# A change to a kernel

A Trainium2 kernel in raw Bass. Each change is traced through the code before it is run; then its result is given, and at the end why.

## The inputs

From the reference program:

~~~python
D_MODEL = 1024
BATCH = 1
SEQ = 256
DEPTH = 2
CHUNK = 64
N_MIXERS = 2
N_CONV_LAYERS = (DEPTH + 1) // 2
N_MLA_LAYERS = DEPTH // 2
CONV_WIDTH = 31
MLA_HEADS = 8
MLA_NOPE = 128
MLA_ROPE = 64
MLA_V = 128
MLA_Q_RANK = 384
MLA_KV_RANK = 256
ROPE_THETA = 10000.0
Q_BLOCK = 128
PEER_HEADS = 8
PEER_N_KEYS = 128
PEER_N_EXPERTS = PEER_N_KEYS * PEER_N_KEYS
PEER_D_QUERY = 256
PEER_TOPK = 16
PEER_TOKEN_BLOCK = 128
LN_EPS = 1e-5
RMS_EPS = 1e-6
DEEPNORM_ALPHA = (2 * DEPTH) ** 0.25
DEEPNORM_BETA = (8 * DEPTH) ** -0.25
kernel_name = 'hybrid_conv_mla_peer_deepnorm'
_drawn_inputs = setup_inputs
def setup_inputs(seed: int = 0) -> dict:
    key = jax.random.key(seed)
    ks = jax.random.split(key, 32)
    f32 = jnp.float32
    D, L, Lc, Lm = D_MODEL, DEPTH, N_CONV_LAYERS, N_MLA_LAYERS
    nrm = lambda k, shape, s: jax.random.normal(k, shape, f32) * s
    gain = lambda k, shape: 1.0 + 0.02 * jax.random.normal(k, shape, f32)
    x = jax.random.normal(ks[0], (BATCH, SEQ, D), f32)
    offsets = jax.random.randint(ks[1], (BATCH, 1), 0, 4096, dtype=jnp.int32)
    positions = offsets + jnp.arange(SEQ, dtype=jnp.int32)[None, :]
    return {
        'x': x,
        'positions': positions,
        'conv_w_in': nrm(ks[2], (Lc, D, 2 * D), D ** -0.5),
        'conv_b_in': nrm(ks[3], (Lc, 2 * D), 0.02),
        'conv_w_dw': nrm(ks[4], (Lc, CONV_WIDTH, D), CONV_WIDTH ** -0.5),
        'conv_b_dw': nrm(ks[5], (Lc, D), 0.02),
        'conv_ln_g': gain(ks[6], (Lc, D)),
        'conv_ln_b': nrm(ks[7], (Lc, D), 0.02),
        'conv_w_out': nrm(ks[8], (Lc, D, D), D ** -0.5 * DEEPNORM_BETA),
        'conv_b_out': nrm(ks[9], (Lc, D), 0.02),
        'mla_w_in': nrm(ks[10], (Lm, D, MLA_Q_RANK + MLA_KV_RANK + MLA_ROPE), D ** -0.5),
        'mla_q_norm': gain(ks[11], (Lm, MLA_Q_RANK)),
        'mla_kv_norm': gain(ks[12], (Lm, MLA_KV_RANK)),
        'mla_w_uq': nrm(ks[13], (Lm, MLA_Q_RANK, MLA_HEADS * (MLA_NOPE + MLA_ROPE)), MLA_Q_RANK ** -0.5),
        'mla_w_uk': nrm(ks[14], (Lm, MLA_KV_RANK, MLA_HEADS * MLA_NOPE), MLA_KV_RANK ** -0.5),
        'mla_w_uv': nrm(ks[15], (Lm, MLA_KV_RANK, MLA_HEADS * MLA_V), MLA_KV_RANK ** -0.5 * DEEPNORM_BETA),
        'mla_w_out': nrm(ks[16], (Lm, MLA_HEADS * MLA_V, D), (MLA_HEADS * MLA_V) ** -0.5 * DEEPNORM_BETA),
        'peer_w_q': nrm(ks[17], (L, D, PEER_HEADS * PEER_D_QUERY), D ** -0.5),
        'peer_sub_keys': nrm(ks[18], (L, 2, PEER_N_KEYS, PEER_D_QUERY // 2), (PEER_D_QUERY // 2) ** -0.5),
        'peer_u': nrm(ks[19], (L, PEER_N_EXPERTS, D), D ** -0.5),
        'peer_v': nrm(ks[20], (L, PEER_N_EXPERTS, D), DEEPNORM_BETA),
        'ln1_g': gain(ks[21], (L, D)),
        'ln1_b': nrm(ks[22], (L, D), 0.02),
        'ln2_g': gain(ks[23], (L, D)),
        'ln2_b': nrm(ks[24], (L, D), 0.02),
    }
def setup_inputs(seed=0):
    import zlib
    import numpy as np
    out = dict(_drawn_inputs(seed))
    spreads = {}
    factors = {'mla_q_norm': 8.0, 'mla_kv_norm': 8.0}
    for name, (base, spread) in spreads.items():
        noise = np.random.default_rng([zlib.crc32(name.encode()), seed]).standard_normal(out[name].shape)
        drawn = base * np.exp(spread * noise) if base else spread * noise
        out[name] = __import__('jax').numpy.asarray(drawn.astype(out[name].dtype))
    for name, factor in factors.items():
        out[name] = (out[name] * factor).astype(out[name].dtype)
    return out
~~~

## The kernel

This version passes the check below. Parts that the changes do not touch are left out, as marked.

~~~python
from contextlib import ExitStack
import concourse.bass as bass
from concourse import mybir
F32 = mybir.dt.float32
F32R = mybir.dt.float32r
F16 = mybir.dt.float16
I32 = mybir.dt.int32
U32 = mybir.dt.uint32
ACT = mybir.ActivationFunctionType
ALU = mybir.AluOpType
AX = mybir.AxisListType
P = 128
D = 1024
T = 256
HALVES = T // P
KD = D // P
DEPTH = 2
ALPHA = float((2 * DEPTH) ** 0.25)
LN_EPS = 1e-5
RMS_EPS = 1e-6
TAPS = 31
PAD = TAPS - 1
ROW = PAD + T + 2
PE_CHUNKS = (5, 6)
POOL_CHUNK = 7
DIAG_LOADS = 4
DIAG_AT = (4, 7, 10, 13)
ROWS_AT, COPY_AT = 20, 20
LANES = ((0, 1), (2, 3))
SHARED, SHARED_TAPS = 4, 22
AHEAD = 12
GLU_AT = {28: 2, 42: 3, 56: 4, 70: 5, 84: 6, 98: 7}
PRODUCTS = 6
GROUPS = 4
WARM_START, WARM_X, WARM_NORM, WARM_SILU = 10, 4, 16, 7
PER_GROUP = KD // GROUPS
HEADS = 8
NOPE, ROPE = 128, 64
Q_RANK, KV_RANK = 384, 256
KQ, KKV = Q_RANK // P, KV_RANK // P
CHUNK = 64
SCALE = float((NOPE + ROPE) ** -0.5)
MASKED = -1e30
PH = 8
NKEYS = 128
TOPK = 16
HP = 2 * PH
LOWEST = -3.0e38
RING = 3
RAW = 4
BANKS = 4
EARLY = 35
PAIRS = (NKEYS - 1 - EARLY) // 2
CHOSEN_AT = 32
EXP_AT = 24
# ... lines 56 to 62 stand in the diff
SET_ROWS = [PH * TOPK // _groups for _, _groups in SETS]
SET_ENDS = [sum(SET_ROWS[:_i + 1]) for _i in range(len(SETS))]
SET_AT = [P - sum(_n for _n, _ in SETS[:_i + 1]) for _i in range(len(SETS))]
SIDE_GROUPS = sum(_groups for _, _groups in SETS)
SIDE_ROWS = sum(SET_ROWS)
SIDE_BUFS = 5
MINE = 0 if SET_AT[-1] < 64 else 64 if SET_AT[-1] < 96 else 96
# ... lines 70 to 76 stand in the diff
for _d in range(SIDE_ROWS):
    _at = 1 + _d // 2 if _d < FIRST_DOTS else 7 + (_d - FIRST_DOTS) * (PAIRS - 8) // (SIDE_ROWS - FIRST_DOTS)
    DOT_PAIRS.setdefault(_at, []).append(_d)
SECOND_FROM = 8
SIDE_GELU_AT = 2
SIDE_STEP = (115 - SIDE_GELU_AT - 2) / SIDE_ROWS
SIDE_SUMS_AT = {SIDE_GELU_AT + 2 + int(_d * SIDE_STEP): _d for _d in range(SIDE_ROWS)}
GATE_SCALE = 2.0 ** 15
assert EARLY + 2 * PAIRS == NKEYS - 1 and PAIR_OF[-1] < PAIRS
assert len(BATCH_OF) == BATCHES and len(SIDE_SUMS_AT) == SIDE_ROWS
def set_of(d):
    return next(i for i, end in enumerate(SET_ENDS) if d < end)
OUT_EARLY = (12, 15, 19)
OUT_HIGHS = (3, 4, 5, 6, 7, 8, 8, 8)
OUT_LAG, OUT_WHOLE, OUT_TURN = 2, 2, 3
ANGLES_AT = (16, 24, 32, 40)
TRIG_AT = 64
TAIL = 8
COLUMNS = NKEYS - TAIL
FIRST_COLUMNS, LAST_COLUMNS = 2, 3
Y_CHUNKS = 4
STREAM = [("conv_in", 2 * KD), ("conv_out", KD), ("wq0", HP), ("u0", NKEYS), ("v0", NKEYS),
          ("mla_in", KQ + KKV + 1), ("mla_out", KD), ("wq1", HP), ("u1", NKEYS), ("v1", NKEYS)]
FIRST, BLOCKS = {}, {}
_g = 0
for _name, _n in STREAM:
    FIRST[_name], BLOCKS[_name] = _g, _n
    _g += _n
# ... lines 105 to 111 stand in the diff
A_BLOCKS = A_RANK[-1]
LEAD = {"wq0": 4, "mla_in": KQ + KKV + 1, "wq1": 4}
LEAD_COLS = 512
PROJECTED = {"wq0": KD}
PROJECTED["u0"] = PROJECTED["wq0"] + HP - LEAD["wq0"]
PROJECTED["wq1"] = PROJECTED["u0"] + NKEYS
PROJECTED["u1"] = PROJECTED["wq1"] + HP - LEAD["wq1"]
PARTS = 2
PART = KD // PARTS
X_PARTS = 4
X_PART = KD // X_PARTS
SPLITS_BEFORE = [X_PARTS + HALVES * GROUPS + HALVES * PARTS * _n for _n in range(2 * DEPTH - 1)]
C_BIN, C_BDW, C_LNG, C_LNB, C_TAPS = 0, 2 * KD, 3 * KD, 4 * KD, 5 * KD
CONV_COLS = 5 * KD + KD * TAPS
M_FREQ = KQ + KKV
MLA_COLS = KQ + KKV + 1
LN_ROWS = [3, 2, 2, 2]
TURN_AFTER = (4, 2)
GROW_FROM, GROW_EVERY = 64 * T // DT - 2, 8
FAR = {}
def far(name, n, slot):
    FAR[FIRST[name] + n] = slot
for _n, _room in enumerate((91, 99, 107, 44, 52)):
    far("conv_out", RING + _n, _room)
for _n, _room in enumerate((64, 75, 83, 0)):
    far("wq0", _n, _room)
V_FAR = (0, 8, 16, 24, 32, 40, 48, 56)
V_FAR_LATE = 64
for _layer in range(DEPTH):
    _late = [_i for _i in range(GROW_FROM, NKEYS + (LEAD["mla_in"] if _layer == 0 else 0)) if _i not in FULL_V]
    for _n, _i in enumerate(_late):
        _k = _n % (len(V_FAR) + RING)
        if _k < len(V_FAR):
            far(f"v{_layer}", _i, V_FAR[_k])
far("v0", NKEYS + 3, V_FAR_LATE)
for _n, _room in enumerate((74, 82, 90, 12, 100)):
    far("mla_out", RING + _n, _room)
for _n, _room in enumerate((112, 120, 0, 20)):
    far("wq1", _n, _room)
OUT_LOWS_POOL = [FIRST["conv_out"] + _n for _n in (1, 2, 3, 4, 5, 7)]
USED_BEFORE, RING_SLOT = {}, {}
_last = {}
for _c in range(_g):
    if _c in FULL:
        continue
    if _c in FAR:
        _home = ("far", FAR[_c])
    else:
        _home = min(range(RING), key=lambda slot: _last.get(slot, slot - RING))
        RING_SLOT[_c] = _home
    if _home in _last and (_c not in FAR or _last[_home] >= _c - 2 * (len(V_FAR) + RING)):
        USED_BEFORE[_c] = _last[_home] + 1
    _last[_home] = _c
EXTRA = (120, 124)
EXTRA_FROM, EXTRA_TO = 4, (NKEYS + KQ + KKV + 1, NKEYS)
def extra_rooms(c):
    for layer in range(DEPTH):
        if FIRST[f"u{layer}"] + EXTRA_FROM <= c < FIRST[f"v{layer}"] + EXTRA_TO[layer]:
            return EXTRA
    return ()
RAW_SLOT, BEFORE, LANDED, HIGHS, LOWS = {}, {}, {}, {}, {}
_last, _loads, _lows, _highs = {}, {}, {}, 0
for _c in range(_g):
    _slot = min(range(RAW + len(extra_rooms(_c))), key=lambda slot: _last.get(slot, slot - 2 * RAW))
    if _slot in _last:
        BEFORE[_c] = _last[_slot]
    _last[_slot] = _c
    _loads[_slot] = _loads.get(_slot, 0) + 1
    RAW_SLOT[_c], LANDED[_c] = _slot, 16 * _loads[_slot]
    if _c not in FULL:
        _highs += 1
        _lows[_slot] = _lows.get(_slot, 0) + 1
        HIGHS[_c], LOWS[_c] = _highs, _lows[_slot]
SLOTS = 1 + max(RAW_SLOT.values())
def last_high(c):
    n = c - FIRST["v0"] if c < FIRST["mla_in"] else c - FIRST["v1"]
    return min(_g - 1, c + RING + max(0, n - GROW_FROM + 1) // GROW_EVERY)
def a_after(c):
    v0 = FIRST["v0"] if c < FIRST["mla_in"] else FIRST["v1"]
    n = c - v0
    before_last = COLUMNS - LAST_COLUMNS - 1
    if n < before_last:
        blocks = range(n + RING, n + RING + 1)
    elif n == before_last:
        blocks = range(n + RING, n + KD)
    elif n == COLUMNS - 1:
        blocks = range(before_last + KD, NKEYS)
    else:
        blocks = range(0)
    return [v0 + m for m in blocks]
def bank_of(n):
    return (n + RING) % BANKS
def pair_banks(pair):
    first = bank_of(EARLY + 2 * pair)
    return slice(first, first + 2)
def merged_rank(pair):
    return sum(p not in FULL_PAIRS for p in range(pair + 1))
def gated_tokens(pair):
    return BATCH * sum(p <= pair for p in PAIR_OF)
def program(nc, x_rows, x_cols, positions, conv_par, diag, mla_par, ln_par, keys, w_uq, w_uk, w_uv,
            u_rows, blocks, out):
    with ExitStack() as ctx:
        def sb(name, shape, dtype=F32):
            return ctx.enter_context(nc.sbuf_tensor(name, shape, dtype))
        def sem(name):
            return ctx.enter_context(nc.semaphore(name))
        big_at = -(-nc.sbuf_base // 32) * 32
        big = sb("big", [P, NKEYS, T])
        far_homes = nc.alloc_sbuf_tensor_at("far_homes", [P, NKEYS, T], F32R, offset=big_at)
        extra_raw = nc.alloc_sbuf_tensor_at("extra_raw", [P, len(EXTRA), D], F32, offset=big_at + 4 * T * EXTRA[0])
        raw = sb("raw", [P, RAW, D])
        high = sb("high", [P, RING, D], F32R)
        low = sb("low", [P, RING, D], F32R)
        xT_at = -(-nc.sbuf_base // 32) * 32
        xT = sb("xT", [P, KD, 2, T], F32R)
        beside_xT = nc.alloc_sbuf_tensor_at("beside_xT", [P, KD, 2, T], F32, offset=xT_at)
        xT_high, xT_low = xT[:, :, 0, :], xT[:, :, 1, :]
        cross = sb("cross", [P, 2, T])
        x = sb("x", [P, HALVES, D])
        aux = sb("aux", [P, 3 * D])
        ident = sb("ident", [P, P])
        ones = sb("ones", [P, P])
        index2 = sb("index2", [P, BATCHES, 2, BATCH, 2], F16)
        gate2 = sb("gate2", [P, BATCHES, 2, BATCH, 2], F16)
        iota16 = sb("iota16", [P, P], F16)
        warm = sb("warm", [P, 4])
        stats = sb("stats", [P, 64])
        mla_p = sb("mla_p", [P, MLA_COLS])
        picks = sb("picks", [P, 2, SIDE_ROWS])
        side_hid = sb("side_hid", [P, SIDE_ROWS])
        columns = sb("columns", [P, KD, DT])
        x_full = yT = columns
        work = ctx.enter_context(nc.psum_tensor("work", [P, 4, 512], F32))
        y = ctx.enter_context(nc.psum_tensor("y", [P, 4, 512], F32))
        def room(slot, width, dtype=None):
            flat = big[:].rearrange("p b t -> p (b t)")[:, slot * T:slot * T + width]
            return flat if dtype is None else flat.bitcast(dtype)
        hid = room(0, NKEYS * DT).rearrange("p (b t) -> p b t", t=DT)
        side_x = [room(SIDE_ROOM + 4 * n, D) for n in range(len(SETS))]
        side_sum = side_x
        side_rows = [room(SIDE_ROOM + 4 * (len(SETS) + n), D) for n in range(SIDE_BUFS)]
        own_picks = beside_xT[:, 0:4, 0, DT:DT + P // 2].rearrange("p (s h) k -> p s h k", s=2)
        pick_ids = picks[:, 0, :].bitcast(I32)
        selector = [cross[:, 0, n * P:(n + 1) * P] for n in range(len(SETS))]
        iota = room(126, P)
        xT_in = room(0, KD * T).rearrange("p (k t) -> p k t", k=KD)
        conv_p = room(8, CONV_COLS)
        value_gate = room(52, KD * T).rearrange("p (k t) -> p k t", k=KD)
        padded = room(14, KD * ROW).rearrange("p (k t) -> p k t", k=KD)
        conv = room(24, KD * T).rearrange("p (k t) -> p k t", k=KD)
        rows_n = room(32, HALVES * D).rearrange("p (h n) -> p h n", h=HALVES)
        row_stats = room(10, 64)
        diagonals = room(60, len(PE_CHUNKS) * TAPS * P).rearrange("p (c m) -> p c m", m=TAPS * P)
        products = room(0, PRODUCTS * T).rearrange("p (s t) -> p s t", t=T)
        pool_sums = room(40, 2 * T).rearrange("p (s t) -> p s t", s=2)
        keysT = room(73, 2 * NKEYS).rearrange("p (s n) -> p s n", s=2)
        queryT = room(112, HP * T).rearrange("p (j t) -> p j t", j=HP)
        scores = room(96, HALVES * HP * NKEYS).rearrange("p (j n) -> p j n", n=NKEYS)
        top_v = room(80, HALVES * HP * TOPK)
        cand_v = room(84, HALVES * PH * TOPK)
        cand_i = room(85, HALVES * PH * TOPK, U32)
        in_wide, shift, keep = room(86, T, U32), room(87, T, U32), room(88, T, U32)
        rank1_u, rank2_u = room(89, T, U32), room(93, T, U32)
        top_u = room(90, HALVES * HP * TOPK, U32)
        rest = [room(92, NKEYS), room(95, NKEYS)]
        gate_sum = room(94, HALVES * PH)
        gate_inv = room(94, T)[:, P:P + HALVES * PH]
        gate_scaled = room(90, T)
        cands = room(112, HALVES * PH * CANDS).rearrange("p (j c) -> p j c", c=CANDS)
        rank2 = room(42, 2 * T, F16).rearrange("p (s k d) -> p s k d", s=2, d=2)
        ids16 = room(82, T, F16)
        match = room(96, 16 * T, F16).rearrange("p (s k i) -> p s k i", s=2, i=TOPK)
        picked = room(44, 16 * T, F16).rearrange("p (s k i) -> p s k i", s=2, i=TOPK)
        by8 = room(96, 8 * T, F16).rearrange("p (s k i) -> p s k i", s=2, i=8)
        by4 = room(104, 4 * T, F16).rearrange("p (s k i) -> p s k i", s=2, i=4)
        by2 = room(108, 2 * T, F16).rearrange("p (s k i) -> p s k i", s=2, i=2)
        onehots = aux[:].bitcast(F16).rearrange("p (s q n) -> p s q n", s=2, q=3)
        chosen = aux[:, 16 * P:16 * P + 3 * T].rearrange("p (q t) -> p q t", q=3)
        lead_rows = room(60, HALVES * LEAD_COLS).rearrange("p (h n) -> p h n", h=HALVES)
        lat_rows = room(112, HALVES * 3 * T).rearrange("p (h n) -> p h n", h=HALVES)
        lat_sq = room(124, Q_RANK)
        k_rot = room(123, T).rearrange("p (s t) -> p s t", s=1)
        rms_sum, rms_root, rms_inv = (stats[:, 40 + 4 * n:44 + 4 * n] for n in range(3))
        rms_eps = stats[:, 52:53]
        angle, turns, turns_hi, turns_lo = (aux[:, 2 * D + n * T:2 * D + (n + 1) * T] for n in range(4))
        pos_i = turns_lo.bitcast(I32)
        sinT, cosT = angle, turns
        latent_n = room(118, (KQ + KKV) * T).rearrange("p (k t) -> p k t", t=T)
        k_turned = room(27, T).rearrange("p (s t) -> p s t", s=1)
        mask = room(30, 3 * P)
        queries = room(32, 12 * T).rearrange("p (j t) -> p j t", t=T)
        q_turned = room(44, 4 * T).rearrange("p (j t) -> p j t", t=T)
        turn_tmp = room(7, 4 * T).rearrange("p (j t) -> p j t", t=T)
        keys_n = room(50, HEADS * T).rearrange("p (j t) -> p j t", t=T)
        values = room(58, HALVES * D).rearrange("p (h n) -> p h n", n=D)
        probs = room(66, 2 * 3 * P).rearrange("p (s n) -> p s n", s=2)
        probsT = room(69, 2 * 3 * P).rearrange("p (s n) -> p s n", s=2)
        att_st = room(72, 64)
        uq_w = room(74, 12 * KQ * P).rearrange("p (j k c) -> p j k c", k=KQ, c=P)
        uk_w = room(92, HEADS * KKV * P).rearrange("p (j k c) -> p j k c", k=KKV, c=P)
        uv_w = room(100, KKV * D).rearrange("p (k n) -> p k n", n=D)
        k_masked = room(108, 2 * T).rearrange("p (q t) -> p q t", q=2)
        landed = [sem(f"block_landed_{s}") for s in range(SLOTS)]
        high_made = sem("high_made")
        low_made = [sem(f"low_made_{s}") for s in range(SLOTS)]
        x_full_ok = sem("xT_whole_made")
        block_used = sem("block_used")
        emptied = sem("emptied")
        xT_in_ok = [sem(f"xT_input_in_{part}") for part in range(X_PARTS)]
        first_landed = sem("first_half_block_landed")
        second_landed = sem("second_half_block_landed")
        first_high = sem("first_half_block_high")
        second_high = sem("second_half_block_high")
        first_low = sem("first_half_block_low")
        second_low = sem("second_half_block_low")
        diag_in = [sem(f"diagonals_in_{c}") for c in range(len(PE_CHUNKS))]
        conv_par_in = sem("conv_parameters_in")
        keys_in = sem("keys_in")
        x_in = sem("x_in")
        ln_in = [sem(f"ln_rows_in_{n}") for n in range(2 * DEPTH)]
        w_uq_in = sem("query_weights_in")
        w_ukv_in = sem("key_and_value_weights_in")
        mla_par_in = sem("mla_parameters_in")
        consts = sem("constants_made")
        pool_fill = sem("pool_fill")
        a_high = sem("a_high_made")
        a_low = sem("a_low_made")
        x_ready = [sem("x_half_0_normalised"),
                   sem("x_half_1_normalised")]
        x_turned = sem("x_transposed")
        xT_hi_ok = sem("xT_high_made")
        xT_lo_ok = sem("xT_low_made")
        y_half = sem("first_half_combined")
        var_ok = sem("variance_made")
        std_ok = sem("std_made")
        v_step = sem("vector_step")
        glu_ok = sem("glu_made")
        conv_done = sem("conv_done")
        product_ok = sem("tap_products_made")
        pool_step = sem("pool_step")
        pool_conv = sem("conv_on_pool")
        pe_conv = sem("conv_on_tensor_engine")
        pe_conv_ok = sem("conv_on_tensor_engine_copied")
        rows_mm = sem("conv_rows_transposed")
        cvar_ok = sem("conv_variance_made")
        cstd_ok = sem("conv_std_made")
        norm_ok = sem("conv_normalised")
        cols_mm = sem("conv_columns_transposed")
        silu_ok = sem("silu_made")
        score_mm = sem("scores_made")
        score_ok = sem("scores_copied")
# ... lines 363 to 365 left out
        chosen_mm = sem("chosen_transposed")
# ... lines 367 to 404 left out
        picks_in = [sem(f"side_choice_in_{n}") for n in range(len(SETS))]
        side_x_in = [sem(f"side_tokens_in_{n}") for n in range(len(SETS))]
        side_in = [sem(f"side_rows_in_{n}") for n in range(SIDE_BUFS)]
# ... lines 408 to 504 left out
        def _(pool):
# ... lines 506 to 534 left out
            for layer in range(DEPTH):
# ... lines 536 to 541 left out
                def fetch_picks(i, g):
                    n, rows, end_row = SETS[i][0], SET_ROWS[i], SET_ENDS[i]
# ... lines 544 to 547 left out
                def fetch_tokens(i, g):
                    n = SETS[i][0]
                    nc.gpsimd.dma_start(side_x[i][n * g:n * (g + 1)],
                                        x[SET_AT[i]:SET_AT[i] + n, 1, :]).then_inc(side_x_in[i], 16)
                for g in range(SETS[0][1]):
                    fetch_picks(0, g)
                for g in range(SETS[0][1]):
                    fetch_tokens(0, g)
                pool.wait_ge(picks_in[0], 16 * SETS[0][1] * (layer + 1))
                def gather(n):
                    if layer or n >= SIDE_BUFS:
                        pool.wait_ge(side_used, 2 * SIDE_ROWS * layer + max(0, n - SIDE_BUFS + 1))
                    rows, at = (u_rows, n) if n < SIDE_ROWS else (v_rows, n - SIDE_ROWS)
                    nc.gpsimd.indirect_dma_start(
                        out=side_rows[n % SIDE_BUFS], out_offset=None, in_=rows,
                        in_offset=bass.IndirectOffsetOnAxis(ap=pick_ids[:, at:at + 1], axis=0),
                        element_offset=layer * NKEYS * NKEYS * D
                    ).then_inc(side_in[n % SIDE_BUFS], 16)
                for n in range(2 * SIDE_ROWS):
                    gather(n)
                    i, groups = n - SECOND_FROM, SETS[1][1]
# ... lines 569 to 584 left out
        def _(pe):
# ... lines 586 to 843 left out
            for layer in range(DEPTH):
# ... lines 845 to 1007 left out
                for c in range(first, first + FIRST_COLUMNS):
# ... lines 1009 to 1011 left out
                for c in range(first, first + FIRST_COLUMNS):
                    combine_columns(c, (c - first) % KD, range(Y_CHUNKS, KD), c == first).then_inc(block_used, 1)
                last = first + COLUMNS - LAST_COLUMNS
                for c in range(first + FIRST_COLUMNS, last):
                    wait_both(c)
                    combine_columns(c, (c - first) % KD, range(KD), False).then_inc(block_used, 1)
                for c in range(last, first + COLUMNS):
                    wait_both(c)
                for k in range(KD):
                    for c in range(last, first + COLUMNS):
                        columns_wide(c, (c - first) % KD, k, False)
                    for c in range(last, first + COLUMNS):
                        mm = columns_narrow(c, (c - first) % KD, k, c == first + COLUMNS - 1)
                        if k == KD - 1 and c < first + COLUMNS - 1:
# ... lines 1026 to 1031 left out
        def _(act):
# ... lines 1033 to 1163 left out
            for layer in range(DEPTH):
# ... lines 1165 to 1256 left out
                def gelu_pair(pair):
                    n, here = EARLY + 2 * pair, gated_tokens(pair)
                    banks = work[:, pair_banks(pair)]
                    if pair not in FULL_PAIRS:
# ... lines 1261 to 1281 left out
                def place(b):
                    done = EARLY + 2 * PAIR_OF[b]
# ... lines 1284 to 1286 left out
                for pair in range(PAIRS):
                    n = u0 + EARLY + 2 * pair
                    act.wait_ge(block_used, n + 2)
                    if pair not in FULL_PAIRS:
# ... lines 1291 to 1320 left out
                for c in range(v0, end - TAIL):
# ... lines 1322 to 1329 left out
                    if c == end - TAIL - LAST_COLUMNS:
# ... lines 1331 to 1351 left out
        def _(dve):
# ... lines 1353 to 1514 left out
            def gate(layer, b):
                before = batches_before(layer)
                done = EARLY + 2 * PAIR_OF[b]
# ... lines 1518 to 1538 left out
            def rows_of(layer, n):
                loads_of_layer = len(range(n % SIDE_BUFS, 2 * SIDE_ROWS, SIDE_BUFS))
                dve.wait_ge(side_in[n % SIDE_BUFS], 16 * (layer * loads_of_layer + n // SIDE_BUFS + 1))
                return side_rows[n % SIDE_BUFS]
            def side_dot(layer, d):
                rows = rows_of(layer, d)
                if d == 0 or d in SET_ENDS:
                    dve.wait_ge(side_x_in[set_of(d)], 16 * SETS[set_of(d)][1] * (layer + 1))
                V.scalar_tensor_tensor(rows, rows, 1.0, side_x[set_of(d)], ALU.mult, ALU.mult,
                                       accum_out=side_hid[:, d:d + 1]).then_inc(side_used, 1)
            def gate_blocks(layer):
# ... lines 1550 to 1562 left out
                step(V.tensor_scalar(gate_scaled[:, 0:DT], y[:, 1, 0:DT], GATE_SCALE, None, ALU.mult))
                V.tensor_copy(gate2[:, :, 1], by_batch(gate_scaled[:, 0:DT]))
                for s in range(2):
                    step(V.tensor_copy(index2[:, :, s], by_batch(y[:, 0, s * T:s * T + DT])))
                step(V.tensor_tensor(gate2[:, :, 0], by_batch(gate_scaled[:, 0:DT]), gate2[:, :, 1],
# ... lines 1568 to 1572 left out
                for pair in range(PAIRS):
                    n, b = EARLY + 2 * pair, BATCH_OF.get(pair)
                    more = b is not None and b + 2 < BATCHES
                    if pair not in FULL_PAIRS:
# ... lines 1577 to 1591 left out
            def a_lo(layer, n):
                if n in FULL_V:
# ... lines 1594 to 1597 left out
            def combine(layer):
# ... lines 1599 to 1605 left out
                for i, (n, groups) in enumerate(SETS):
# ... lines 1607 to 1623 left out
                for c in range(v0, end - TAIL):
# ... lines 1625 to 1628 left out
                    if c == end - TAIL - LAST_COLUMNS:
# ... lines 1630 to 1998 left out
~~~

## The check

Each version is built for the chip and then run in the instruction-level simulator with its race detector on. The run must end, and the outputs must be finite and agree with the reference within bounds. A version can fail by a data race, a semaphore race, a deadlock, NaN or inf, wrong values, a read of memory that it has not written, or a refusal by the build. The simulator fills memory that was never written with NaN and refuses most reads of bytes that still belong to an earlier tile.

## Change 1, to the kernel above

~~~diff
--- before.py
+++ after.py
@@ -56,7 +56,7 @@
 TALL, WIDE = 4, 4
 CANDS = TALL * TOPK + (TOPK - TALL) * WIDE
 BATCH = 8
-SETS = ((64, 2), (8, 16))
+SETS = ((64, 2), (16, 8))
 SIDE = sum(_n for _n, _ in SETS)
 DT = T - SIDE
 SIDE_ROOM = NKEYS * DT // T
@@ -70,7 +70,7 @@
 BATCHES = DT // BATCH
 PAIR_OF = [_b * (PAIRS - 3) // (BATCHES - 1) for _b in range(BATCHES)]
 BATCH_OF = {_pair: _b for _b, _pair in enumerate(PAIR_OF)}
-FULL_PAIRS = {2, *PAIR_OF}
+FULL_PAIRS = {2, 4, 6, 8, *PAIR_OF}
 MERGED = PAIRS - len(FULL_PAIRS)
 FIRST_DOTS = 12
 DOT_PAIRS = {}
@@ -105,7 +105,7 @@
 def whole(layer, n):
     late = n - EARLY
     return n < EARLY or n == NKEYS - 1 or late // 2 in FULL_PAIRS
-FULL_V = [_n for _n in range(FIRST_COLUMNS, COLUMNS - LAST_COLUMNS) if _n % 7 == 3]
+FULL_V = [_n for _n in range(FIRST_COLUMNS, COLUMNS - LAST_COLUMNS) if _n % 4 == 3]
 FULL = {FIRST[f"u{_layer}"] + _n for _layer in range(DEPTH) for _n in range(NKEYS) if whole(_layer, _n)}
 FULL |= {FIRST[f"v{_layer}"] + _n for _layer in range(DEPTH) for _n in FULL_V}
 A_RANK = [sum(_m not in FULL_V for _m in range(_n + 1)) for _n in range(NKEYS)]
~~~

### Trace

**Step 1. Hunks.**
- `SETS` second entry goes from (8, 16) to (16, 8). This changes `SIDE`, `DT`, `BATCHES`, `SIDE_ROOM`, `SET_ROWS`, `SET_AT`, `GROW_FROM`, the rooms of `side_x` and `side_rows`, and the widths of `columns`, `index2`, `gate2`, `hid`, `picks` and `side_hid`.
- `FULL_PAIRS` gains 4, 6, 8. This changes `FULL`, `MERGED` and the ring homes of the u blocks.
- `FULL_V` takes n % 4 == 3. This changes `FULL`, `A_RANK`, the far rooms and the ring homes.

**Step 2. Derived numbers.** `SIDE` goes 72 to 80 and `DT` 184 to 176. `BATCHES` goes 23 to 22, and 176 = 22·8 is exact. `SET_ROWS` is [64, 16] and `SIDE_ROWS` is 80. `SET_AT` is [64, 48], and `MINE` stays 0. `columns` shrinks by 8·8·4 = 256 bytes. `picks` grows by 64 and `side_hid` by 32, so space does not tighten.

**Step 3. Do the schedule tables stay consistent?** `PAIRS` is 46. `PAIR_OF[b]` = 43b // 21 gives 0, 2, 4, 6, 8, ..., 40, 43, all distinct and below 46. `FULL_PAIRS` is exactly these 22, since the added 2, 4, 6, 8 are already batch pairs. `SIDE_STEP` is 111/80 = 1.3875. Being above 1, it gives 80 distinct keys, the last 4 + 109 = 113. The last dot falls at pair 7 + 67·38 // 68 = 44. Both asserts close.

**Step 4. Semaphore counts of the side rows.** `gather` runs n = 0..159. Each of 5 buffers gets 32 loads per layer, and `rows_of` computes `len(range(n % 5, 160, 5))` = 32. The last trip n = 159 in layer 0 waits 16·32 = 512 on `side_in[4]`, which matches. For n = 5 the wait on `side_used` is 1, the release of row 0. `side_dot` waits 16·`SETS[i][1]`, which for set 1 is now 128. `fetch_tokens` for set 1 writes `side_x[1][16g:16g+16]` with g up to 7, ending at 128. These follow the constants.

**Step 5. Far rooms of the v blocks.** `GROW_FROM` is 16384 // 176 − 2 = 91. The late list is 92, 93, 94, 96, 97, 98, 100, 101, ... Index 7 (block 101) takes rooms 56..64, which covers `hid` blocks up to 93. Even `last_high(97)` = 100 does not yet admit block 101, and `last_high(98)` = 98 + 3 + 1 does, with blocks past 93 consumed. For layer 0, block 131 has index 33 and would take room 0, but the override gives 64..72. That needs `hid` through block 104, long consumed. Blocks 132 and 133 move to rooms 8 and 16. `turn_tmp` (7..11) overlaps room 8, but it is MLA work whose waits are left out. No fault is shown here.

**Step 6. `FULL_V` edges.** It runs 3, 7, ..., 115, and 116 is not in it. In `a_after`, `before_last` = 116 and its branches partition the blocks as before. The counters derive from `A_RANK`. This closes on the printed formulas, while the consumer code `a_lo` is partly left out.

**Step 7. Where do the side buffers now lie?** `SIDE_ROOM` was 92 and is now 128·176 // 256 = 88. `side_x[0]` is rooms 88..92, `side_x[1]` 92..96, and `side_rows` 96..116. The `EXTRA` rooms 120..128 stay clear, and `hid` ends exactly at 88. Which fixed rooms in 88..92 are new neighbours? They are `keep` 88, `rank1_u` 89, `top_u` 90 and `gate_scaled = room(90, T)`. Before, `side_x[0]` began at 92 and `gate_scaled` lay clear of it, inside the last `hid` blocks.

**Step 8. Is `gate_scaled` dead when `side_x[0]` is filled?** In `gate_blocks`, VectorE writes `gate_scaled[:, 0:DT]` from `y[:, 1, 0:DT]`, on all partitions. It then reads it for `gate2[:, :, 1]` and `gate2[:, :, 0]`. Those bytes are elements 512..687 of the 1024-wide `side_x[0]` row. Pool issues `fetch_tokens(0, g)` for both groups right after `fetch_picks(0, g)`, with no wait between those loops. `side_dot(layer, 0)` at pair 1 comes after the gate writes and multiplies by `side_x[0]`. A DMA landing first has its token values overwritten; one landing during the reads damages the gates. Only a Pool wait on the last `gate2` read would separate them. Printed lines show none, and Pool's opening waits (536 to 541) are left out. `own_picks` is a token-partition view separate from the transposed choice in `y`, so side fetching has no evident need for `gate_scaled`.

**Step 9. Older neighbours.** `rest`, `rank2_u`, `gate_sum` and `gate_inv` at 92..96 were already under the side buffers. They belong to routing before the choices exist. `keep`, `rank1_u` and `top_u` look like the same stage. `gate_scaled` alone is used after the choice is transposed.

**Step 10. Weighing.** Counts and tables hold. The moved `side_x[0]` over `gate_scaled` is the serious finding. The forecast is an unordered DMA write against VectorE accesses in room 90, reported as a data race. The remaining doubt is the unseen Pool wait.

Verdict before the run: it fails with a data race (chance of passing: 27 in 100).

### Result

The version failed with a data race.

~~~text
RaceCondition: Single-core race (core 0)
WRITE(big) without proper synchronization with prior op WRITE(big) that updates side_tokens_in_0 to 16, but this WRITE only waited on side_tokens_in_0 >= 0. The prior op is SDMA packets on SWDGE queue 0 (qPoolDynamic) engines 0,1,2,3,4,5,6,7,8,9,10,11,12,13,14,15 (#2 on engine 0).
Prior Instruction I-1737 :  PL DMACopy out=[dt.float32@big_set+22528:[[32768, 64], [1, 1024]]] in=[dt.float32@x_set+132096:[[2048, 64], [1, 1024]]] queue=qPoolDynamic mode=Copy oob_is_err=True cce_op=AluOpType.bypass single_packet=False ant_dge_precooked=False  update:S[side_tokens_in_0]+=16
Current Instruction I-16676 : DVE TensorScalarPtr wait:S[chosen_transposed]>=1 out=[dt.float32@big_set+23040:[[32768, 128], [1, 176]]] in=[dt.float32@y_set+512:[[2048, 128], [1, 176]], 32768] op0=AluOpType.mult reverse0=False op1=AluOpType.bypass reverse1=False apply_transpose=False is_tensor_scalar_addr=False is_scalar_tensor_tensor=False is_tensor_tensor_scan=False negate_second_output=False  update:S[vector_step]++1
~~~

## Trying a fix

Steps 7 and 8 found this fault. The `side_tokens_in_0` DMA writes `big` elements 22528 to 23551, rooms 88 to 92. VectorE's `gate_scaled` write starts at 23040, room 90, having waited only on `chosen_transposed`. Holding `SIDE_ROOM` at 92 separates them.

~~~diff
--- before.py
+++ after.py
@@ -60,5 +60,5 @@
 SIDE = sum(_n for _n, _ in SETS)
 DT = T - SIDE
-SIDE_ROOM = NKEYS * DT // T
+SIDE_ROOM = max(92, NKEYS * DT // T)
 SET_ROWS = [PH * TOPK // _groups for _, _groups in SETS]
 SET_ENDS = [sum(SET_ROWS[:_i + 1]) for _i in range(len(SETS))]
~~~

`side_x` returns to rooms 92 to 100 and `side_rows` to 100 to 120, where the passing version had them, so `gate_scaled` and also `uq_w`, rooms 74 to 92, are clear of them again. Nothing grows and the `EXTRA` rooms stay free. The remaining risk is a fault that this one hid: the moved far rooms of blocks 132 and 133, the larger `GROW_FROM`, or a left-out line with an old count. Chance of passing: 70 in 100.

The patched version passed the check.

The run confirms that, with the side buffers back at rooms 92 to 120, the race is gone and no second fault shows; the patched version was not run on a chip. This cures the fault, since the bytes no longer meet. All of the change's hunks stay. Given up are the four rooms that the smaller `hid` freed. The literal 92 is not tied to `gate_scaled`, and no printed assert keeps `side_rows` below `EXTRA` at room 120.

## Why change 1 failed

A DMA's write and an engine's write to the same bytes need a wait or an explicit drain between them, or separate addresses. Here the address of `side_x` is computed from `DT`, while `gate_scaled = room(90, T)` is fixed. Before the change, `SIDE_ROOM` at 92 kept them apart with no semaphore.

On the chip (not run) the outcome depends on timing. If the copy lands first, elements 512 to 687 of each row are overwritten with gates before `side_dot` reads them; if it lands after the gate write but before the last gate read, the gates are damaged.

The trace in hindsight. The forecast was right, and for the real cause. Steps 7 and 8 decided it.

Step 7's list of fixed views in rooms 88 to 92 is incomplete. `uq_w` is 12·3·128 = 4608 wide from room 74, so it covers rooms 74 to 92, and `diagonals` is 2·31·128 = 7936 wide from room 60, so it reaches the end of room 90. The far homes at rooms 90 and 91 also touch the range. The message names none of these, and the verdict does not rest on them. The patched version takes the side buffers out of that range again. Recounting gives the same 22 batch pairs, last dot at pair 44, 32 loads per buffer, and `GROW_FROM` 91.

Step 8 left open Pool's opening lines, and the message closes that doubt: nothing ordered the gate write with the copy. Its statement that only a Pool wait would separate the two is too wide: the patched version passed by moving the buffers, with no new wait. Step 9's statement that `keep`, `rank1_u` and `top_u` look like the earlier stage rests on left-out code; the message does not name them. Step 5's `turn_tmp` question also rests on left-out waits, and the passing run shows no fault there.

To carry over. When a size change moves buffers whose start is computed from it, list every scratch view at a fixed address in the newly covered range and find what orders its uses with the accesses to the moved buffer, in both directions where a loop repeats them.
